# A change to a kernel

A Trainium2 kernel in raw Bass. Each change is traced through the code before it is run; then its result is given, and at the end why.

## The inputs

From the reference program:

~~~python
D_MODEL = 1024
BATCH = 1
SEQ = 512
DEPTH = 1
DEC_BATCH = 8
DEC_SEQ = 4
PAST_LEN = 4096
PAGE_SIZE = 128
D_MIX = D_MODEL
D_CONV = D_MIX // 2
CONV_GROUPS = 8
CONV_W = 3
D_MLSTM = D_MIX - D_CONV
MLSTM_HEADS = 4
MLSTM_DH = D_MLSTM // MLSTM_HEADS
MLSTM_CHUNK = 64
D_IN = 3 * D_CONV + 4 * D_MLSTM + 2 * MLSTM_HEADS
PEER_HEADS = 8
PEER_NKEYS = 128
PEER_NEXP = PEER_NKEYS * PEER_NKEYS
PEER_DKEY = 256
PEER_DHALF = PEER_DKEY // 2
PEER_TOPK = 16
PEER_BLOCK = 256
EPS = 1e-6
kernel_name = "hybrid_conv_mlstm_peer_adaln_step"
_drawn_inputs = setup_inputs
def setup_inputs(seed: int = 0) -> dict:
    key = jax.random.key(seed)
    ks = jax.random.split(key, 32)
    nrm = jax.random.normal
    f32 = jnp.float32
    D = D_MODEL
    return {
        "x_prompt": nrm(ks[0], (BATCH, SEQ, D), f32),
        "x_sample": nrm(ks[1], (DEC_BATCH, DEC_SEQ, D), f32),
        "c_prompt": nrm(ks[2], (BATCH, D), f32),
        "c_sample": nrm(ks[3], (DEC_BATCH, D), f32),
        "state_conv": 0.5 * nrm(ks[4], (DEPTH, DEC_BATCH, CONV_W - 1, D_CONV), f32),
        "state_mlstm_C": 0.1 * nrm(ks[5], (DEPTH, DEC_BATCH, MLSTM_HEADS, MLSTM_DH, MLSTM_DH), f32),
        "state_mlstm_n": 0.1 * nrm(ks[6], (DEPTH, DEC_BATCH, MLSTM_HEADS, MLSTM_DH), f32),
        "state_mlstm_m": 0.5 * nrm(ks[7], (DEPTH, DEC_BATCH, MLSTM_HEADS), f32),
        "w_mod": 0.5 * D ** -0.5 * nrm(ks[8], (DEPTH, D, 6 * D), f32),
        "b_mod": 0.02 * nrm(ks[9], (DEPTH, 6 * D), f32),
        "g_mix": 1.0 + 0.02 * nrm(ks[10], (DEPTH, D), f32),
        "w_in": D ** -0.5 * nrm(ks[11], (DEPTH, D, D_IN), f32),
        "w_conv": CONV_W ** -0.5 * nrm(ks[12], (DEPTH, CONV_W, D_CONV), f32),
        "b_i": 0.1 * nrm(ks[13], (DEPTH, MLSTM_HEADS), f32),
        "b_f": jnp.linspace(3.0, 6.0, MLSTM_HEADS, dtype=f32)[None, :] + 0.1 * nrm(ks[14], (DEPTH, MLSTM_HEADS), f32),
        "g_conv": 1.0 + 0.02 * nrm(ks[15], (DEPTH, D_CONV), f32),
        "g_mlstm": 1.0 + 0.02 * nrm(ks[16], (DEPTH, D_MLSTM), f32),
        "w_out": D_MIX ** -0.5 * nrm(ks[17], (DEPTH, D_MIX, D), f32),
        "g_ffn": 1.0 + 0.02 * nrm(ks[18], (DEPTH, D), f32),
        "w_pq": D ** -0.5 * nrm(ks[19], (DEPTH, D, PEER_HEADS * PEER_DKEY), f32),
        "sub_keys": PEER_DHALF ** -0.5 * nrm(ks[20], (DEPTH, 2, PEER_HEADS, PEER_NKEYS, PEER_DHALF), f32),
        "u_tab": D ** -0.5 * nrm(ks[21], (DEPTH, PEER_NEXP, D), f32),
        "v_tab": nrm(ks[22], (DEPTH, PEER_NEXP, D), f32),
        "g_final": 1.0 + 0.02 * nrm(ks[23], (D,), f32),
    }
def setup_inputs(seed=0):
    import zlib
    import numpy as np
    out = dict(_drawn_inputs(seed))
    spreads = {}
    factors = {'g_conv': 50.509, 'g_mlstm': 50.652, 'g_final': 25.113, 'g_ffn': 14.475}
    for name, (base, spread) in spreads.items():
        noise = np.random.default_rng([zlib.crc32(name.encode()), seed]).standard_normal(out[name].shape)
        drawn = base * np.exp(spread * noise) if base else spread * noise
        out[name] = __import__('jax').numpy.asarray(drawn.astype(out[name].dtype))
    for name, factor in factors.items():
        out[name] = (out[name] * factor).astype(out[name].dtype)
    return out
~~~

## The kernel

This version passes the check below. Parts that the changes do not touch are left out, as marked.

~~~python
from contextlib import ExitStack
import concourse.bass as bass
from concourse import mybir
F32 = mybir.dt.float32
F32R = mybir.dt.float32r
U32 = mybir.dt.uint32
ALU = mybir.AluOpType
ACT = mybir.ActivationFunctionType
AXX = mybir.AxisListType.X
P = 128
D = 1024
KT = D // P
TP = 512
NB, NL = 8, 4
TS = NB * NL
T = TP + TS
HF = T // 2
NH = 4
DH = 128
DC = 512
CT = DC // P
NSEQ = 1 + NB
# ... lines 23 to 26 left out
NMA, NMS, NMOD = 8, 20, 24
PAIR_AFTER = {n: NMA + i for i, n in enumerate((1, 2, 3, 5, 6, 7, 9, 10, 11, 13, 14, 15))}
NQ, NC, NOUT, NPQ = 16, 12, KT, HP
U_CONV = 1 + NQ
U_OUT = U_CONV + NC
U_PQ = U_OUT + NOUT
NU = U_PQ + NPQ
RAW = 6
TABS = 4
GR = 32 + NH
# ... lines 37 to 41 left out
for _name, _n in (("g_mix", KT), ("g_ffn", KT), ("g_final", KT), ("g_conv", CT), ("g_mlstm", NH),
                  ("w_conv", 3 * CT), ("b_mod", 6 * KT)):
# ... lines 44 to 60 left out
UG = 6
NIT = 2 * P
L2_DOTS = 10
# ... lines 64 to 78 stand in the diff
AT_UNIT = {i: p for p, (kind, i, u) in enumerate(STREAM) if kind == "unit"}
N_YT = NCH + 121
S_YX = 122
# ... lines 82 to 96 left out
def build(nc, a, o):
    with ExitStack() as ctx:
        base, top = 17408, 229344
        ctx.enter_context(nc.sbuf_tensor("arena", [P, (top - 16512) // 4 - 8], F32))
        def at(name, shape, offset, dt=F32):
            n = 4
            for s in shape[1:]:
                n *= s
            assert base <= offset and offset + n <= top and offset % 32 == 0, (name, offset, n)
            return nc.alloc_sbuf_tensor_at(name, shape, dt, offset=offset)
        pos = [base]
        def keep(name, shape, dt=F32):
# ... lines 109 to 111 left out
            t = at(name, shape, pos[0], dt)
            pos[0] += -(-n // 32) * 32
            return t
        xT = keep("xT", [P, KT, T])
        mod = keep("mod", [P, 6 * KT, NSEQ])
        amod = keep("amod", [P, 2, KT, NSEQ])
# ... lines 118 to 123 left out
        bmask = keep("bmask", [TS, NB])
        sel = keep("sel", [NH, NH, P])
        eps = keep("eps", [P, 1])
        idle = keep("idle", [P, 2])
# ... lines 128 to 133 stand in the diff
        R0 = pos[0]
        MIX_AT = R0
        RAW_AT = R0 + 23392
# ... lines 137 to 142 left out
        TAIL = C_AT + 17408 + 8224 + 768
# ... lines 144 to 155 left out
        xc = at("xc", [P, CT, T], C_AT)
        bg = at("bg", [P, CT, T], C_AT + 8704)
        up = at("up", [P, CT, 2 + TP], C_AT + 17408)
        us = at("us", [P, CT, NB, 2 + NL], C_AT + 17408 + 8224)
# ... lines 160 to 171 left out
        bselr = at("bselr", [GR, NH, P], TAIL + 6 * 2176 + 256 + 2048, F32R)
        cp = at("cp", [P, CT, 2], WS_AT + 16384)
        cs = at("cs", [P, CT, NB, 2], WS_AT + 16384 + 32)
        grp = at("grp", [GR, T], TAIL + 2176)
        erow = at("erow", [GR, T], TAIL + 2 * 2176)
        drow = at("drow", [GR, T], TAIL + 3 * 2176)
        grHi = at("grHi", [GR, T], C_AT + 17408 + 2 * 2176, F32R)
        grLo = at("grLo", [GR, T], C_AT + 17408 + 3 * 2176, F32R)
# ... lines 180 to 188 left out
        ktok = mix("ktok", [P, NH + 1, DH])
        vtok = mix("vtok", [P, NH + 1, DH])
        vw = mix("vw", [P, NH, DH + 1])
        er = mix("er", [P, EW + TS])
        vsw = mix("vsw", [TS, DH])
        vsm = mix("vsm", [TS, NB, DH])
        csb = mix("csb", [P, NB, DH])
        cst = mix("cst", [P, NH, DH])
        wsm = mix("wsm", [TS, NB])
        npo = mix("npo", [P, NH])
        n0 = mix("n0", [P, NH, NB])
        at_ = TAIL + 6 * 2176 + 256
        wib = at("wib", [P, NH, TS + NB], at_)
# ... lines 202 to 204 left out
        nso = at("nso", [P, NH, NB], at_ + 1824)
        bsel = at("bsel", [8, CT, P], MIX_AT)
        c2 = at("c2", [P, KT, 2 * NSEQ], MIX_AT + 2048, F32R)
# ... lines 208 to 213 stand in the diff
        sc = at("sc", [P, NST, HP, NKEY], Z_AT)
        qT = at("qT", [P, 2, T], Z_AT + 40960)
# ... lines 216 to 264 left out
        ps = ctx.enter_context(nc.psum_tensor("ps", [P, 8, 512], F32))
        def pair(n):
            s = 0 if U_CONV <= n < U_OUT else 2 * (n % 2)
# ... lines 268 to 277 left out
            return (0, 1, 6, 7)[n % 4]
        def sem(name):
# ... lines 280 to 286 stand in the diff
        s_sq = sem("square_ready")
        s_ssq = sem("square_added")
# ... lines 289 to 292 left out
        s_modr = sem("mod_rows_ready")
# ... lines 294 to 305 left out
        s_ev = sem("projection_evacuated")
# ... lines 307 to 326 left out
        s_den = sem("denominator_done")
        s_drow = sem("denominator_rows_ready")
# ... lines 329 to 335 left out
        s_hm = sem("head_output_ready")
        s_vw = sem("weighted_values_ready")
        s_stp = sem("state_product_done")
        s_stc = sem("state_ready")
# ... lines 340 to 343 left out
        s_y = sem("mixer_normed")
# ... lines 345 to 379 left out
        s_dch = sem("vector_chain")
# ... lines 381 to 385 left out
            def link(ins):
                n[0] += 1
                ins.then_inc(s, 1)
                eng.wait_ge(s, n[0])
# ... lines 390 to 396 left out
        def over(ap, n):
            return ap.unsqueeze(len(ap.shape)).broadcast_to(list(ap.shape) + [n])
        block = ctx.enter_context(nc.Block())
# ... lines 400 to 405 stand in the diff
                    if kind == "unit":
                        sp.wait_ge(s_wlo, i + 1)
                    elif NMA <= i < NMS:
                        sp.wait_ge(s_mlo, 2 * (i - NMA) + u + 1)
                    else:
                        sp.wait_ge(s_modp, i + 1)
# ... lines 412 to 419 stand in the diff
            sp.dma_start(n0[:], a["n0"]).then_inc(s_n0, 16)
# ... lines 421 to 427 stand in the diff
                sp.wait_ge(s_stc, h + 1)
                sp.dma_start(o["C_s"][:, h], csb[:]).then_inc(s_out, 16)
                if h + 1 < NH:
                    sp.wait_ge(s_out, 16 * (h + 1))
                    sp.dma_start(csb[:], a["C0"][:, h + 1]).then_inc(s_c0, 16)
            sp.dma_start(o["C_p"], cst[:]).then_inc(s_out, 16)
            sp.dma_start(o["n_p"], npo[:]).then_inc(s_out, 16)
            sp.dma_start(o["n_s"], nso[:]).then_inc(s_out, 16)
            sp.dma_start(o["m"], mout).then_inc(s_out, 16)
            sp.wait_ge(s_convout, 1)
            sp.dma_start(o["conv_p"], cp[:]).then_inc(s_out, 16)
            sp.dma_start(o["conv_s"], cs[:]).then_inc(s_out, 16)
            for q in range(p, AT_UNIT[U_PQ]):
                load(q)
            sp.wait_ge(s_gbc, CT + NH)
            sp.dma_start(keys[:], a["keys"]).then_inc(s_key, 16)
            for q in range(AT_UNIT[U_PQ], len(STREAM)):
                load(q)
            def table(n):
                if n >= TABS:
                    sp.wait_ge(s_tlo, n - TABS + 1)
                sp.dma_start(tab[:, n % TABS], a["tab"][n].rearrange("p (k e) -> p k e", k=KT)).then_inc(s_tab[n % TABS], 16)
            def gelu_back(c):
                if c >= 4:
                    sp.wait_ge(s_gcp, c - 3)
                sp.dma_start(gin[:, c % 4], ga_dram[c]).then_inc(s_gin[c % 4], 16)
            def gates_back(q):
                if q >= 2:
                    sp.wait_ge(s_alo, 4 * (q - 1))
                sp.dma_start(gt[:, q % 2], gt_dram[q].rearrange("p b (c t) -> p b c t", c=4)).then_inc(s_gt[q % 2], 16)
            sp.wait_ge(s_out, 160)
            for n in range(NCH - 4):
                table(n)
            sp.wait_ge(s_gst2, 16 * (NTB + 1))
            for b in range(2):
                sp.wait_ge(s_gas[b], 16 * 8)
# ... lines 464 to 471 left out
            for b in range(2):
                sp.wait_ge(s_gas[b], 16 * 65)
# ... lines 474 to 482 left out
            for k in range(KT):
                sp.wait_ge(s_yo, k + 1)
                sp.dma_start(o["y"][:, k], yo[:, k]).then_inc(s_out, 16)
            sp.wait_ge(s_out, 16 * (10 + KT))
        @block.gpsimd
        def _(pool):
# ... lines 489 to 497 left out
            link(pool.affine_select(out=bsel[:], in_=bsel[:], compare_op=ALU.is_ge, fill=0.0, base=0,
                                    pattern=[[P, CT], [1, P]], channel_multiplier=-64))
            pool.affine_select(out=bsel[:], in_=bsel[:], compare_op=ALU.is_ge, fill=0.0, base=63,
                               pattern=[[-P, CT], [-1, P]], channel_multiplier=64)
            pool.affine_select(out=ident[:], in_=ident[:], compare_op=ALU.not_equal, fill=1.0, base=0,
                               pattern=[[-1, P]], channel_multiplier=1)
            for q in range(2):
                link(pool.affine_select(out=id2[:], in_=id2[:], compare_op=ALU.not_equal, fill=1.0, base=-q * NSEQ,
                                        pattern=[[-1, NSEQ]], channel_multiplier=1))
# ... lines 507 to 510 left out
            link(pool.affine_select(out=bmask[:], in_=bmask[:], compare_op=ALU.is_ge, fill=0.0, base=0,
                                    pattern=[[-NL, NB]], channel_multiplier=1))
            pool.affine_select(out=bmask[:], in_=bmask[:], compare_op=ALU.is_ge, fill=0.0, base=NL - 1,
                               pattern=[[NL, NB]], channel_multiplier=-1)
            link(pool.affine_select(out=smask[:], in_=smask[:], compare_op=ALU.is_ge, fill=0.0, base=0,
                                    pattern=[[-NL, NB], [0, NL]], channel_multiplier=1))
            pool.affine_select(out=smask[:], in_=smask[:], compare_op=ALU.is_ge, fill=0.0, base=0,
                               pattern=[[1, TS]], channel_multiplier=-1).then_inc(s_const, 1)
            for p, (kind, i, u) in enumerate(STREAM):
                if kind == "unit":
# ... lines 521 to 523 left out
                elif NMA <= i < NMS:
                    pool.wait_ge(s_mhi, 2 * (i - NMA) + u + 1)
                    if i > NMA:
# ... lines 527 to 544 left out
        def _(pe):
            mm = nc.tensor.matmul
            def square_sum(r):
                pe.wait_ge(s_ssq, KT * (r + 1))
                for h in range(2):
                    last = mm(ps[:, 4 + h, 0:HF], ones[:], rs[:, h * HF:(h + 1) * HF], start=True, stop=True)
                last.then_inc(s_nrm, 1)
            def unit(n, free, made=None):
                pe.wait_ge(s_wlo, n + 1)
                if free:
                    pe.wait_ge(s_ev, free)
                for k in range(KT):
# ... lines 557 to 559 left out
                    for w, x, first, end in ((lo, hHi, k == 0, False), (hi, hHi, False, False),
                                             (hi, hLo, False, k == KT - 1)):
                        for h in range(2):
                            last = mm(pair(n)[:, h], w, x[:, k, h * HF:(h + 1) * HF], start=first, stop=end)
                last.then_inc(s_pj, 1)
# ... lines 565 to 577 stand in the diff
                for k in range(KT):
                    last = mm(ps[0:NSEQ, mod_bank(m), 0:2 * P], cT[:, k, :], raw[:, p:p + 2, k, :], start=(k == 0), stop=(k == KT - 1))
                last.then_inc(s_modp, 1)
            def mod_rows_split(m):
                pe.wait_ge(s_mlo, 2 * (m - NMA + 1))
                pe.wait_ge(s_modr, m - 1)
                for k in range(KT):
                    for w in (mLo, mHi[:, m % 2]):
                        last = mm(ps[0:2 * NSEQ, mod_bank(m), 0:2 * P], c2[:, k, :], w[:, :, k, :],
                                  start=(k == 0 and w is mLo), stop=(k == KT - 1 and w is not mLo))
                last.then_inc(s_modp, 1)
            def mod_columns(m):
                bank, c = (6 if m < NMA // 2 else 2, 18 * (m % 4)) if m < NMA else (7, 18 * (m - (NMA if m < NMS else NMS)))
                pe.wait_ge(s_modr, m + 1)
                for u in range(2):
                    if NMA <= m < NMS:
# ... lines 594 to 600 stand in the diff
            pe.wait_ge(s_silu, 1)
            for m in range(NMA):
# ... lines 603 to 609 stand in the diff
            pe.wait_ge(s_c2, 1)
            for n in range(1, U_CONV):
                unit(n, max(n - 1, 0))
                m = PAIR_AFTER.get(n - 1)
                if m is not None:
                    mod_columns(m)
                m = PAIR_AFTER.get(n)
                if m is not None:
                    mod_rows_split(m)
                if n == 13:
                    pe.wait_ge(s_rows, 1)
                    pe.wait_ge(s_rowx, 1)
                    for h in range(NH):
                        mm(ps[:, 6, 40 * h:40 * h + TS + NB], sel[:, h, :], small[:, 10:50], start=True, stop=True)
                    for w, src in enumerate((row_r, row_li)):
                        for i in range(NH + 1):
                            m = P if i < NH else TS
                            c = 160 + (w * (NH + 1) + i) * NH
                            last = nc.tensor.transpose(ps[0:m, 6, c:c + NH], src[0:NH, i * P:i * P + m], ident[0:NH, 0:NH])
                    last.then_inc(s_col, 1)
# ... lines 630 to 635 stand in the diff
                    for q in range(2):
                        last = mm(ps[0:GR, q, 0:HF], fsel[:, src, :], sq[:, slot, q * HF:(q + 1) * HF],
                                  start=(slot == 0), stop=(slot == 1))
                last.then_inc(s_gst, 1)
            for h in range(NH):
                if h == 0:
                    pe.wait_ge(s_ev, U_CONV)
                    pe.wait_ge(s_colc, 1)
                else:
                    pe.wait_ge(s_stc, h)
# ... lines 646 to 650 left out
                mm(ps[:, 6, :], sel[:, h, :], row_m[:, 0:TP], start=True, stop=True)
                mm(ps[:, 5, 320:320 + TS], sel[:, h, :], row_m[:, TP:T], start=True, stop=True).then_inc(s_bc, 1)
                conv_unit(AFTER_T[h])
                pe.wait_ge(s_tokc, h + 1)
                pe.wait_ge(s_er, h + 1)
                for i, (b, c) in enumerate(((3, 0), (4, 0), (5, 0), (4, 384))):
                    mm(ps[:, b, c:c + TP - i * P], zk[:, h, i * P:(i + 1) * P], zq[:, h, i * P:TP], start=True, stop=True)
                mm(ps[0:TS, 5, 256:256 + TS], zk[:, h, TP:T], zq[:, h, TP:T], start=True, stop=True).then_inc(s_sp, 1)
                if h:
                    pe.wait_ge(s_ev, AFTER_T[h] + 1)
# ... lines 661 to 666 stand in the diff
                       start=(i == 0), stop=(i == NH - 1))
                pe.wait_ge(s_c0, 16 * (h + 1))
                pe.wait_ge(s_qn, 1)
                for b in range(NB):
                    mm(ps[:, 2, 256 + b * NL:256 + (b + 1) * NL], csb[:, b, :], qwi[:, h, b * NL:(b + 1) * NL],
                       start=(b == 0), stop=False)
                mm(ps[:, 2, 256:256 + TS], vtok[0:TS, NH, :], er[0:TS, EW:EW + TS], start=False, stop=True).then_inc(s_num, 1)
                if h == 0:
                    pe.wait_ge(s_mods, 1)
                for i in range(NH):
                    mm(ps[0:GR, 7, i * P:TP], dsel[:, h, :], er[:, EOFF[i]:EOFF[i] + TP - i * P],
                       start=(h == 0 and i == 0), stop=(h == NH - 1 and i == NH - 1))
# ... lines 679 to 697 stand in the diff
                rows = slice(0, 8) if i < CT else slice(32, GR)
                for x in (grHi, grLo):
                    for h in range(2):
                        last = mm(bcast_pair(i)[:, h], bselr[rows, i % 4, :], x[rows, h * HF:(h + 1) * HF],
                                  start=(x is grHi), stop=(x is grLo))
# ... lines 703 to 716 stand in the diff
                unit(n, n - 1, 2 * KT if j == 0 else None)
            def key_scores(j):
                pe.wait_ge(s_ev, U_PQ + j + 1)
# ... lines 720 to 724 left out
                for i, t0 in enumerate(STILES):
                    last = mm(ps[:, b + i // 4, i % 4 * P:(i % 4 + 1) * P], qT[:, j % 2, t0:t0 + P], keys[:, j, :],
# ... lines 727 to 736 left out
            for k in range(KT):
                for x in (hHi, hLo):
                    last = mm(h_rows[:, k * P:(k + 1) * P], x[:, k, TD:T], identR[:], start=(x is hHi), stop=(x is hLo))
            last.then_inc(s_hr, 1)
            def product(n, hi_in, lo_in, bank):
                pe.wait_ge(s_tlo, n + 1)
                for k in range(KT):
                    hi, lo = tHi[:, n % SPL, k, :], tLo[:, n % SPL, k, :]
                    for w, x, first, end in ((lo, hi_in, k == 0, False), (hi, hi_in, False, False),
                                             (hi, lo_in, False, k == KT - 1)):
                        last = mm(ps[:, bank, 0:TD], w, x[:, k, 0:TD], start=first, stop=end)
                last.then_inc(s_prod, 1)
            def gate_product(st):
# ... lines 750 to 752 left out
                for t in range(STEP_TOK):
                    out = ps[:, 4 + t // 4, t % 4 * P:(t % 4 + 1) * P]
                    last = mm(out, oh2[:, st % 2, t, :], w1[:, st % 2, t, :], start=True, stop=True)
# ... lines 756 to 782 left out
        def _(act):
            link = linker(act, s_ach)
            f = nc.scalar.activation
            def square(r, k):
                if r:
                    act.wait_ge(s_x1, KT * (r - 1) + k + 1)
                if k >= 2 or r:
                    act.wait_ge(s_ssq, KT * r + k - 1)
                f(sq[:, k % 2], xT[:, k], ACT.Square).then_inc(s_sq, 1)
# ... lines 792 to 794 left out
            def hi_part(n):
                if n >= NU:
                    return
                p = AT_UNIT[n]
                act.wait_ge(s_raw[p % RAW], 16 * (p // RAW + 1))
                if n >= 2:
                    act.wait_ge(s_pj, n - 1)
                nc.scalar.copy(wHi[:, n % 2], raw[:, p % RAW]).then_inc(s_whi, 1)
# ... lines 803 to 805 left out
            def h_hi(r, k):
                act.wait_ge(s_xn, KT * r + k + 1)
                f(hHi[:, k, 0:TP], hf[:, k, 0:TP], ACT.Identity, bias=mod[:, 3 * r * KT + k, 0:1]).then_inc(s_hhi, 1)
            def evacuate(n, out, func=ACT.Identity, scale=1.0):
                act.wait_ge(s_pj, n + 1)
                f(out.rearrange("p (h t) -> p h t", h=2), pair(n), func, scale=scale).then_inc(s_ev, 1)
            act.sem_inc(s_gelu, 2)
            act.wait_ge(s_cond, 16)
# ... lines 814 to 823 stand in the diff
                    return
                if m >= NMA + 2:
                    act.wait_ge(s_modp, m - 1)
                for u in range(2):
# ... lines 828 to 852 stand in the diff
            for n in range(1, U_CONV):
                kind, i = (n - 1) // 4, (n - 1) % 4
# ... lines 855 to 862 stand in the diff
                    f(row_t[:], row_t[:], ACT.Ln, bias=1.0).then_inc(s_rowe, 1)
                if n == 9:
# ... lines 865 to 868 left out
                if n == 14:
                    act.wait_ge(s_col, 1)
                    f(wib[:].rearrange("p h c -> p (h c)"), ps[:, 6, 0:NH * (TS + NB)], ACT.Identity)
                    rows = ps[:, 6, 160:200].rearrange("p (w i h) -> p w i h", w=2, h=NH)
                    f(rcol[:, :, 0:NH, :], rows[:, :, 0:NH, :], ACT.Identity)
                    f(rcol[0:TS, :, NH, :], rows[0:TS, :, NH, :], ACT.Identity).then_inc(s_colc, 1)
            def conv_out(n):
                if n is None:
                    return
                i, kind = (n - U_CONV) // 3, (n - U_CONV) % 3
                if kind == 1:
# ... lines 880 to 882 left out
                    f(us[:, i, :, 2:2 + NL], ps[:, 1, TP - HF:HF].rearrange("p (b l) -> p b l", l=NL),
                      ACT.Identity).then_inc(s_ev, 1)
                else:
                    evacuate(n, (xc if kind == 0 else bg)[:, i])
                hi_part(n + 2)
            def group_squares(i):
# ... lines 889 to 892 left out
                act.wait_ge(s_hm, i + 1)
                f(sq[:, 1], zq[:, i], ACT.Square).then_inc(s_gsq, 1)
            for h in range(NH):
                act.wait_ge(s_tok, h + 1)
                if h:
                    act.wait_ge(s_stp, h)
                f(ktok[:, 0:NH, :], ps[:, 3, :].rearrange("p (i d) -> p i d", i=NH), ACT.Identity)
                f(vtok[:, 0:NH, :], ps[:, 4, :].rearrange("p (i d) -> p i d", i=NH), ACT.Identity)
                f(ktok[0:TS, NH, :], ps[0:TS, 2, 0:P], ACT.Identity)
# ... lines 902 to 906 left out
                f(er[0:TS, EW:EW + TS], er[0:TS, EW:EW + TS], ACT.Exp, scale=-1.0).then_inc(s_ex, 1)
                conv_out(AFTER_T[h])
# ... lines 909 to 914 stand in the diff
            f(drow[32:GR], drow[32:GR], ACT.Square, scale=EPS ** 0.5).then_inc(s_dsq, 1)
            act.wait_ge(s_gsum, 1)
# ... lines 917 to 919 left out
            for k in range(KT):
                act.wait_ge(s_y, k + 1)
                nc.scalar.copy(hHi[:, k], (xc if k < CT else zq)[:, k % 4]).then_inc(s_hhi, 1)
            for n in range(U_OUT, U_PQ):
                k = n - U_OUT
# ... lines 925 to 944 stand in the diff
            def gelu_copy(c):
                act.wait_ge(s_gin[c % 4], 16 * (c // 4 + 1))
# ... lines 947 to 958 left out
            for j in range(HP):
                evacuate(U_PQ + j, qT[:, j % 2])
                hi_part(U_PQ + j + 2)
# ... lines 962 to 1013 left out
            for k in range(KT):
                square(2, k)
            rms(2)
        @block.vector
        def _(v):
            link = linker(v, s_dch)
            tt, tsc, stt = nc.vector.tensor_tensor, nc.vector.tensor_scalar, nc.vector.scalar_tensor_tensor
            def add_square(r, k):
# ... lines 1022 to 1024 left out
                else:
                    v.wait_ge(s_ssq, KT * r + k)
                    tt(rs[:], rs[:], sq[:, k % 2], ALU.add).then_inc(s_ssq, 1)
            def sample_mod(r, func, m):
                hs = smp(hf[:, :, TP:T])
                return tt(hs, hs, over(m, NL), func)
            def norm_tile(r, k):
                stt(hf[:, k, 0:TP], xT[:, k, 0:TP], amod[:, r, k, 0:1], rs[:, 0:TP], ALU.mult, ALU.mult).then_inc(s_xn, 1)
            def lo_tile(r, k):
                v.wait_ge(s_hhi, (2 * KT if r else 0) + k + 1)
                stt(hLo[:, k, 0:TP], hf[:, k, 0:TP], mod[:, 3 * r * KT + k, 0:1], hHi[:, k, 0:TP].bitcast(F32),
                    ALU.add, ALU.subtract).then_inc(s_hlo, 1)
            def make_h(r):
                v.wait_ge(s_rms, r + 1)
                link(nc.vector.reciprocal(rs[:], rs[:]))
                link(tt(hf[:, :, TP:T], xT[:, :, TP:T], rs[:, TP:T].unsqueeze(1).broadcast_to([P, KT, TS]), ALU.mult))
                if r == 0:
                    v.wait_ge(s_modt, NMA // 2)
                    mod_part(KT, 2 * KT, 6, 0)
                    link(stt(amod[:, 0], mod[:, KT:2 * KT], 1.0, over(span("g_mix"), NSEQ), ALU.add, ALU.mult))
                link(sample_mod(r, ALU.mult, amod[:, r, :, 1:NSEQ]))
                if r == 0:
                    for k in range(KT):
                        norm_tile(r, k)
                    v.wait_ge(s_modt, NMA)
                    mod_part(0, KT, 2, 0)
                sample_mod(r, ALU.add, mod[:, 3 * r * KT:(3 * r + 1) * KT, 1:NSEQ]).then_inc(s_smp, 1)
# ... lines 1052 to 1060 left out
            def mod_part(k0, k1, bank, c):
                link(tt(mod[:, k0:k1], ps[:, bank, c:c + (k1 - k0) * NSEQ].rearrange("p (k s) -> p k s", s=NSEQ),
                        over(vec[:, VEC["b_mod"][0] + k0:VEC["b_mod"][0] + k1], NSEQ), ALU.add))
# ... lines 1064 to 1066 left out
            for i in range(CT):
                for q in range(2):
                    nc.vector.memset(fsel[64 * q:64 * q + 64, i, 2 * i + q:2 * i + q + 1], 1.0 / 64)
            for h in range(NH):
                nc.vector.memset(fsel[:, CT + h, 32 + h:33 + h], 1.0 / DH)
# ... lines 1072 to 1074 left out
            nc.vector.tensor_copy(bselr[32:GR], sel[:])
            link(nc.vector.tensor_copy(bselr[0:8], bsel[:]))
            v.wait_ge(s_silu, 1)
# ... lines 1078 to 1087 stand in the diff
            v.wait_ge(s_ev, 1)
            link(nc.vector.tensor_copy(row_lf[:], row_li[32:32 + NH, :]))
            tsc(row_li[0:NH], row_li[0:NH], gbias[:, 0:1], None, ALU.add)
            link(tsc(row_lf[:], row_lf[:], gbias[:, 1:2], None, ALU.add))
# ... lines 1092 to 1094 left out
            link(nc.vector.tensor_tensor_scan(row_b[:], row_z, row_lf[:], 0.0, ALU.mult, ALU.add))
# ... lines 1096 to 1101 left out
            link(nc.vector.tensor_tensor_scan(row_m[:], row_z, row_t[:], 0.0, ALU.add, ALU.max))
# ... lines 1103 to 1105 left out
            link(tt(row_t[:], row_b[:], row_m[:], ALU.add))
            nc.vector.tensor_copy(mout[:, 0:1], row_t[:, TP - 1:TP])
            nc.vector.tensor_copy(mout[:, 1:NSEQ], row_t[:, TP:T].rearrange("p (b l) -> p b l", l=NL)[:, :, NL - 1])
            tsc(row_li[0:NH, 0:TP], row_r[:, 0:TP], row_m[:, TP - 1:TP], None, ALU.subtract)
            tt(row_li[0:NH, TP:T].rearrange("p (b l) -> p b l", l=NL), rsm, over(ml, NL), ALU.subtract)
            tt(wold, m0, ml, ALU.subtract)
            tt(wi.rearrange("p (b l) -> p b l", l=NL), over(m0, NL), ms, ALU.subtract).then_inc(s_rows, 1)
            gv = grp[:].rearrange("p (h t) -> p h t", h=2)
            v.wait_ge(s_rowx, 1)
            nc.vector.memset(drow[:], 0.0)
            nc.vector.tensor_copy(erow[32:GR], row_t[:])
            link(nc.vector.memset(grp[:], EPS))
            link(nc.vector.memset(grp[32:GR], 0.0))
            v.wait_ge(s_n0, 16)
            v.wait_ge(s_colc, 1)
            link(tt(qwi[:], zq[:, :, TP:T], wib[:, :, 0:TS], ALU.mult))
            tt(smp(qn[:]), smp(qwi[:]), over(n0[:], NL), ALU.mult).then_inc(s_qn, 1)
            v.wait_ge(s_modt, NMS)
            mod_part(2 * KT, 5 * KT, 7, 0)
            nc.vector.memset(up[:, :, 0:2], 0.0)
            link(stt(amod[:, 1], mod[:, 4 * KT:5 * KT], 1.0, over(span("g_ffn"), NSEQ), ALU.add, ALU.mult))
            v.sem_inc(s_mods, 1)
            def conv(i):
                v.wait_ge(s_ev, U_CONV + 3 * (i + 1))
                if i == 0:
                    v.wait_ge(s_state, 16)
                yp, ys = xc[:, i, 0:TP], xc[:, i, TP:T].rearrange("p (b l) -> p b l", l=NL)
                tt(up[:, i, 2:2 + TP], up[:, i, 2:2 + TP], yp, ALU.mult)
                link(tt(us[:, i, :, 2:2 + NL], us[:, i, :, 2:2 + NL], ys, ALU.mult))
                for j in range(3):
                    w = col("w_conv", j * CT + i)
                    if j == 0:
                        tsc(yp, up[:, i, j:j + TP], w, None, ALU.mult)
                        last = tsc(ys, us[:, i, :, j:j + NL], w, None, ALU.mult)
                    else:
                        stt(yp, up[:, i, j:j + TP], w, yp, ALU.mult, ALU.add)
# ... lines 1142 to 1147 stand in the diff
                v.sem_inc(s_gacc, 1)
            for h in range(NH):
                if h:
# ... lines 1151 to 1158 left out
                if h:
                    v.wait_ge(s_stp, h)
                tt(vw[:, :, 0:DH], vtok[:, 0:NH, :], over(rcol[:, 1, 0:NH, h], DH), ALU.mult)
                nc.vector.tensor_copy(vw[:, :, DH], rcol[:, 1, 0:NH, h])
# ... lines 1163 to 1168 stand in the diff
                    last = tt(er[:, c:c + P], er[:, c:c + P], cmask[:], ALU.mult)
                link(tt(er[0:TS, EW:EW + TS], er[0:TS, EW:EW + TS], smask[:], ALU.mult))
                if h:
                    group_add(h - 1)
                v.wait_ge(s_sp, h + 1)
                for i, (b, c) in enumerate(((3, 0), (4, 0), (5, 0), (4, 384))):
                    e = er[:, EOFF[i]:EOFF[i] + TP - i * P]
# ... lines 1176 to 1182 stand in the diff
                tt(zq[:, h, 0:TP], ps[:, 6, :], zo[:, h, 0:TP], ALU.mult)
# ... lines 1184 to 1198 stand in the diff
            link(stt(dsm, dsm, -1.0, dsm, ALU.mult, ALU.max))
            tt(dsm, erow[32:GR, TP:T], dsm, ALU.max)
            stt(dp, ps[32:GR, 7, :], -1.0, dp, ALU.mult, ALU.max).then_inc(s_drow, 1)
            group_add(NH - 1)
            v.wait_ge(s_dsq, 1)
            tt(grp[32:GR], grp[32:GR], drow[32:GR], ALU.add).then_inc(s_gsum, 1)
# ... lines 1205 to 1208 left out
            def mixer_lo(k):
                v.wait_ge(s_hhi, KT + k + 1)
                tt(hLo[:, k], (xc if k < CT else zq)[:, k % 4], hHi[:, k].bitcast(F32), ALU.subtract).then_inc(s_hlo, 1)
            for i in range(CT + NH):
                v.wait_ge(s_gbc, i + 1)
                y = (xc if i < CT else zq)[:, i % 4].rearrange("p (h t) -> p h t", h=2)
                stt(y, y, col("g_conv", i) if i < CT else col("g_mlstm", i - CT), bcast_pair(i),
                    ALU.mult, ALU.mult).then_inc(s_y, 1)
# ... lines 1217 to 1219 left out
            for k in range(KT):
                v.wait_ge(s_ev, U_OUT + k + 1)
                xs = xT[:, k, TP:T].rearrange("p (b l) -> p b l", l=NL)
                ms_ = hf[:, k, TP:T].rearrange("p (b l) -> p b l", l=NL)
# ... lines 1224 to 1229 stand in the diff
            v.wait_ge(s_x1, KT)
            make_h(1)
# ... lines 1232 to 1236 left out
            def row_add(q):
# ... lines 1238 to 1241 left out
                else:
                    v.wait_ge(s_item, q)
                    stt(y_rows, ug[:, slot], act_s[:, k:k + 1], y_rows, ALU.mult, ALU.add).then_inc(s_item, 1)
            def sparse(until):
                while items[0] < until:
# ... lines 1247 to 1257 left out
            v.wait_ge(s_modt, NMOD)
# ... lines 1259 to 1277 left out
            for i in range(NST):
# ... lines 1279 to 1285 left out
                tt(cand[:, :, 0:16], halves[:, :, 0, 0:1].broadcast_to([P, PH, PK]), halves[:, :, 1, :], ALU.add)
                link(tt(cand[:, :, 16:RAGGED].rearrange("p h (a b) -> p h a b", b=8), over(halves[:, :, 0, 1:PK], 8),
                        halves[:, :, 1, 0:8].unsqueeze(2).broadcast_to([P, PH, PK - 1, 8]), ALU.add))
# ... lines 1289 to 1306 left out
                tt(best[:, 0, i, :].rearrange("p (h k) -> p h k", k=PK), tcur[:], over(tcur[:, :, 0], PK),
# ... lines 1308 to 1313 left out
                link(stt(pabf[:, 1], pabf[:, 0], -8.0, pabf[:, 1], ALU.mult, ALU.add))
# ... lines 1315 to 1326 left out
                if i == 0:
                    stt(eidx[:], best[:, 1, 0, :], float(NKEY), best[:, 2, 0, :], ALU.mult, ALU.add).then_inc(s_eidx, 1)
# ... lines 1329 to 1333 left out
            tt(w_, w_, over(ssum[:], PK), ALU.mult).then_inc(s_best, 1)
# ... lines 1335 to 1345 left out
            def one_hots(st):
# ... lines 1347 to 1354 left out
                tt(w1[:, st % 2], oh1[:], over(g_cols[:, at_], P), ALU.mult).then_inc(s_oh, 1)
# ... lines 1356 to 1374 left out
            def flush(s):
# ... lines 1376 to 1379 left out
                stt(xT[:, k, 0:TD], ps[:, late_bank(s), 0:TD], mod[:, 5 * KT + k, 0:1], xT[:, k, 0:TD],
                    ALU.mult, ALU.add).then_inc(s_flush, 1)
# ... lines 1382 to 1412 left out
            for k in range(KT):
                stt(yo[:, k], xT[:, k], col("g_final", k), rs[:], ALU.mult, ALU.mult).then_inc(s_yo, 1)
def kernel(**inputs):
# ... lines 1416 to 1427 left out
    conv = units(w_in[:, 0:3 * DC]).reshape(3, CT, P, KT, P)[[0, 2, 1]].transpose(1, 0, 2, 3, 4).reshape(NC, P, KT, P)
    unit = np.concatenate([units(gates), units(w_in[:, 3 * DC:3584]), conv, units(i["w_out"][0]), units(i["w_pq"][0])])
# ... lines 1430 to 1463 left out
~~~

## The check

Each version is built for the chip and then run in the instruction-level simulator with its race detector on. The run must end, and the outputs must be finite and agree with the reference within bounds. A version can fail by a data race, a semaphore race, a deadlock, NaN or inf, wrong values, a read of memory that it has not written, or a refusal by the build. The simulator fills memory that was never written with NaN and refuses most reads of bytes that still belong to an earlier tile.

## Change 1, to the kernel above

~~~diff
--- before.py
+++ after.py
@@ -64,15 +64,17 @@
 N_SHUF = 56
 G_FIRST, G_SPAN = 57, 60
 N_GELU = NCH + 20
-AFTER_T, AFTER_S, AFTER_D, AFTER_ST = ([17, 21, 24, 27], [18, 22, 25, 28], [19, None, None, None], [20, 23, 26, None])
+AFTER_T, AFTER_S, AFTER_D, AFTER_ST = ([17, 21, 24, 28], [18, 22, 25, None], [19, None, 26, None], [20, 23, 27, None])
 def weight_stream():
     order = [("mod", m, u) for m in range(NMA) for u in range(2)] + [("unit", 0, 0)]
     for n in range(1, U_CONV):
         order.append(("unit", n, 0))
         if n in PAIR_AFTER:
             order += [("mod", PAIR_AFTER[n], 0), ("mod", PAIR_AFTER[n], 1)]
-    order += [("unit", n, 0) for n in range(U_CONV, U_PQ + 1)]
-    order += [("mod", m, u) for m in range(NMS, NMOD) for u in range(2)]
+    order += [("unit", n, 0) for n in range(U_CONV, U_OUT + 1)]
+    order += [("mod", m, u) for m in range(NMS, NMS + 2) for u in range(2)]
+    order += [("unit", n, 0) for n in range(U_OUT + 1, U_PQ + 1)]
+    order += [("mod", m, u) for m in range(NMS + 2, NMOD) for u in range(2)]
     return order + [("unit", n, 0) for n in range(U_PQ + 1, NU)]
 STREAM = weight_stream()
 AT_MOD = {(i, u): p for p, (kind, i, u) in enumerate(STREAM) if kind == "mod"}
@@ -128,6 +130,7 @@
         cT = keep("cT", [P, KT, NSEQ])
         pos_sq = pos[0]
         sq = keep("sq", [P, 2, T])
+        pos_rs = pos[0]
         rs = keep("rs", [P, T])
         fsel = keep("fsel", [P, CT + NH, GR])
         dsel = keep("dsel", [P, NH, GR])
@@ -208,6 +211,7 @@
         ident2 = at("ident2", [2 * NSEQ, NSEQ], MIX_AT + 2048 + 576)
         id2 = at("id2", [2 * NSEQ, NSEQ], Z_AT + 4096)
         mrow = at("mrow", [NSEQ, 2, 2 * P], Z_AT)
+        mrow3 = at("mrow3", [NSEQ, 2, 2 * P], pos_rs)
         mrow2 = at("mrow2", [2 * NSEQ, 2, 2 * P], pos_sq)
         mHi = at("mHi", [P, 2, 2, KT, P], C_AT, F32R)
         mLo = at("mLo", [P, 2, KT, P], C_AT + 16384, F32R)
@@ -280,7 +284,7 @@
             return ctx.enter_context(nc.semaphore(name))
         s_vec = sem("small_inputs_landed")
         s_cond = sem("conditions_landed")
-        s_x = sem("x_landed")
+        s_x = [sem(f"x_landed{i}") for i in range(KT // 2)]
         s_const = sem("constants_ready")
         s_raw = [sem(f"raw_landed{i}") for i in range(RAW)]
         s_silu = sem("silu_ready")
@@ -400,6 +404,8 @@
         @block.sync
         def _(sp):
             sp.dma_start(cT[:], a["cT"]).then_inc(s_cond, 16)
+            for k in range(0, KT, 2):
+                sp.dma_start(xT[:, k:k + 2], a["xT"][:, k:k + 2]).then_inc(s_x[k // 2], 16)
             def load(p):
                 if p >= RAW:
                     kind, i, u = STREAM[p - RAW]
@@ -412,8 +418,7 @@
                 sp.dma_start(raw[:, p % RAW], a["w"][p]).then_inc(s_raw[p % RAW], 16)
             for p in range(AT_UNIT[1]):
                 load(p)
-                if p == 1:
-                    sp.dma_start(xT[:], a["xT"]).then_inc(s_x, 16)
+                if p == 5:
                     sp.dma_start(vec[:], a["vecs"]).then_inc(s_vec, 16)
                     sp.dma_start(small[:, 0:10], a["rows"]).then_inc(s_vec, 16)
             sp.dma_start(us[:, :, :, 0:2], a["sconv"]).then_inc(s_state, 16)
@@ -421,7 +426,7 @@
             sp.dma_start(csb[:], a["C0"][:, 0]).then_inc(s_c0, 16)
             p = AT_UNIT[1]
             for h in range(NH):
-                until = AT_UNIT[[26, 29, 32, 35][h]]
+                until = [AT_UNIT[26], AT_UNIT[29], AT_UNIT[31], AT_UNIT[33]][h]
                 for q in range(p, until):
                     load(q)
                 p = until
@@ -565,13 +570,13 @@
             def mod_bank(m):
                 if m < NMA:
                     return m % 2
-                return 4 + m % 2 if m < NMS else 6
+                return 4 + m % 2 if m < NMS else (0, 1, 6, 6)[m - NMS]
             def mod_rows(m):
                 p = AT_MOD[m, 0] % RAW
                 for u in range(2):
                     q = AT_MOD[m, u]
                     pe.wait_ge(s_raw[q % RAW], 16 * (q // RAW + 1))
-                if m >= NMS:
+                if m == NMOD - 1:
                     pe.wait_ge(s_modr, m)
                 elif m >= 2:
                     pe.wait_ge(s_modr, m - 1)
@@ -594,7 +599,8 @@
                         last = mm(ps[:, bank, c + NSEQ * u:c + NSEQ * (u + 1)], mrow2[:, m % 2, u * P:(u + 1) * P], ident2[:],
                                   start=True, stop=True)
                     else:
-                        last = mm(ps[:, bank, c + NSEQ * u:c + NSEQ * (u + 1)], mrow[:, m % 2, u * P:(u + 1) * P],
+                        rows = mrow3 if m in (NMS, NMS + 1) else mrow
+                        last = mm(ps[:, bank, c + NSEQ * u:c + NSEQ * (u + 1)], rows[:, m % 2, u * P:(u + 1) * P],
                                   ident[0:NSEQ, 0:NSEQ], start=True, stop=True)
                 last.then_inc(s_modt, 1)
             pe.wait_ge(s_const, 2)
@@ -603,7 +609,7 @@
                 mod_rows(m)
                 if m:
                     mod_columns(m - 1)
-                if m == NMA - 3:
+                if m == 2:
                     square_sum(0)
             mod_columns(NMA - 1)
             unit(0, 0, 0)
@@ -630,6 +636,15 @@
             def conv_unit(n):
                 if n is not None:
                     unit(n, n)
+            def state_product(h, small_bank, banks):
+                pe.wait_ge(s_vw, h + 1)
+                pe.wait_ge(s_hm, h + 1)
+                for i in range(NH):
+                    mm(ps[:, small_bank, 0:DH + 1], ktok[:, i, :], vw[:, i, :], start=(i == 0), stop=(i == NH - 1))
+                mm(ps[:, small_bank, 136:136 + NB], ktok[0:TS, NH, :], wsm[:], start=True, stop=True)
+                for i, b in enumerate(banks):
+                    last = mm(ps[:, b, :], ktok[0:TS, NH, :], vsm[:, 4 * i:4 * i + 4, :], start=True, stop=True)
+                last.then_inc(s_stp, 1)
             def group_sum(i):
                 pe.wait_ge(s_gsq, i + 1)
                 for slot, src in ((0, i), (1, CT + i)):
@@ -661,6 +676,9 @@
                     group_sum(h - 1)
                     pe.wait_ge(s_gacc, h)
                 conv_unit(AFTER_S[h])
+                if h == NH - 1:
+                    mod_rows(NMS)
+                    mod_rows(NMS + 1)
                 pe.wait_ge(s_p, h + 1)
                 for i in range(NH):
                     mm(ps[:, 6, i * P:TP], vtok[:, i, :], er[:, EOFF[i]:EOFF[i] + TP - i * P],
@@ -679,19 +697,16 @@
                 mm(ps[0:GR, 5, 288:288 + TS], dsel[:, h, :], qn[:, h, :], start=True, stop=False)
                 mm(ps[0:GR, 5, 288:288 + TS], dsel[0:TS, h, :], er[0:TS, EW:EW + TS], start=False, stop=True).then_inc(s_den, 1)
                 conv_unit(AFTER_D[h])
-                pe.wait_ge(s_vw, h + 1)
-                pe.wait_ge(s_hm, h + 1)
-                for i in range(NH):
-                    mm(ps[:, 2, 0:DH + 1], ktok[:, i, :], vw[:, i, :], start=(i == 0), stop=(i == NH - 1))
-                mm(ps[:, 2, 136:136 + NB], ktok[0:TS, NH, :], wsm[:], start=True, stop=True)
-                for i, b in enumerate((3, 4)):
-                    last = mm(ps[:, b, :], ktok[0:TS, NH, :], vsm[:, 4 * i:4 * i + 4, :], start=True, stop=True)
-                last.then_inc(s_stp, 1)
+                if h == NH - 1:
+                    pe.wait_ge(s_modr, NMS + 2)
+                    group_sum(NH - 1)
+                if h < NH - 1:
+                    state_product(h, 2, (3, 4))
                 conv_unit(AFTER_ST[h])
-            pe.wait_ge(s_ev, U_OUT)
-            group_sum(NH - 1)
+            pe.wait_ge(s_drow, 1)
+            mod_columns(NMS)
+            mod_columns(NMS + 1)
             pe.wait_ge(s_glo, 1)
-            pe.wait_ge(s_stc, NH)
             for i in range(CT + NH):
                 if i >= 4:
                     pe.wait_ge(s_y, i - 1)
@@ -703,14 +718,14 @@
                 last.then_inc(s_gbc, 1)
             for n in range(U_OUT, U_PQ):
                 unit(n, max(n - 1, U_OUT), KT if n == U_OUT else None)
-            mod_rows(NMS)
-            mod_rows(NMS + 1)
-            mod_columns(NMS)
+                if n == U_OUT:
+                    pe.wait_ge(s_y, CT + NH)
+                    state_product(NH - 1, 6, (4, 5))
+            pe.wait_ge(s_stc, NH)
+            mod_rows(NMS + 2)
             square_sum(1)
-            mod_rows(NMS + 2)
-            mod_columns(NMS + 1)
+            mod_columns(NMS + 2)
             mod_rows(NMS + 3)
-            mod_columns(NMS + 2)
             mod_columns(NMS + 3)
             def query(j):
                 n = U_PQ + j
@@ -814,10 +829,10 @@
             f(cT[:], cT[:], ACT.Silu).then_inc(s_silu, 1)
             def mod_rows_out(m):
                 act.wait_ge(s_modp, m + 1)
-                if m >= 2:
+                if m >= 2 and m not in (NMS, NMS + 1):
                     act.wait_ge(s_modt, m - 1)
-                rows, n = (mrow2, 2 * NSEQ) if NMA <= m < NMS else (mrow, NSEQ)
-                b = m % 2 if m < NMA else 4 + m % 2 if m < NMS else 6
+                rows, n = (mrow2, 2 * NSEQ) if NMA <= m < NMS else (mrow3 if m in (NMS, NMS + 1) else mrow, NSEQ)
+                b = m % 2 if m < NMA else 4 + m % 2 if m < NMS else (0, 1, 6, 6)[m - NMS]
                 f(rows[:, m % 2], ps[0:n, b, 0:2 * P], ACT.Identity).then_inc(s_modr, 1)
             def mod_hi(m):
                 if m >= NMS:
@@ -828,25 +843,23 @@
                     p = AT_MOD[m, u]
                     act.wait_ge(s_raw[p % RAW], 16 * (p // RAW + 1))
                     nc.scalar.copy(mHi[:, m % 2, u], raw[:, p % RAW]).then_inc(s_mhi, 1)
+            for k in range(KT):
+                act.wait_ge(s_x[k // 2], 16)
+                square(0, k)
             for m in range(NMA):
                 mod_rows_out(m)
-                if m == 0:
-                    act.wait_ge(s_x, 16)
-                if m < KT // 2:
-                    square(0, 2 * m)
-                    square(0, 2 * m + 1)
-                if m == NMA - 3:
+                if m == 1:
                     act.wait_ge(s_const, 2)
                     rms(0)
                 if m == NMA - 2:
                     hi_part(0)
+                    hi_part(1)
             h_hi_samples(0)
             for k in range(KT):
                 h_hi(0, k)
-                if k == 3:
-                    hi_part(1)
             act.wait_ge(s_hlo, KT)
             mod_hi(NMA)
+            mod_hi(NMA + 1)
             evacuate(0, row_li[:])
             hi_part(2)
             dest = (zq, zk, zv, zo)
@@ -855,8 +868,9 @@
                 evacuate(n, dest[kind][:, i], ACT.Sigmoid if kind == 3 else ACT.Identity, DH ** -0.5 if kind == 1 else 1.0)
                 hi_part(n + 2)
                 if n in PAIR_AFTER:
-                    mod_hi(PAIR_AFTER[n] + 1)
                     mod_rows_out(PAIR_AFTER[n])
+                    if PAIR_AFTER[n] + 2 < NMS:
+                        mod_hi(PAIR_AFTER[n] + 2)
                 if n == 4:
                     act.wait_ge(s_rowa, 1)
                     link(f(row_t[:], row_t[:], ACT.Exp))
@@ -909,6 +923,9 @@
                 conv_out(AFTER_S[h])
                 conv_out(AFTER_D[h])
                 conv_out(AFTER_ST[h])
+                if h == NH - 1:
+                    mod_rows_out(NMS)
+                    mod_rows_out(NMS + 1)
             f(idle[:, 0:1], eps[:], ACT.Sqrt)
             group_squares(NH - 1)
             act.wait_ge(s_drow, 1)
@@ -925,20 +942,15 @@
                 evacuate(n, hf[:, k])
                 if k:
                     square(1, k - 1)
-                if n + 2 <= U_PQ:
-                    hi_part(n + 2)
+                hi_part(n + 2)
             square(1, KT - 1)
-            mod_rows_out(NMS)
-            mod_rows_out(NMS + 1)
             rms(1)
+            mod_rows_out(NMS + 2)
             h_hi_samples(1)
             for k in range(KT):
                 h_hi(1, k)
                 if k == 1:
-                    mod_rows_out(NMS + 2)
-                if k == 5:
                     mod_rows_out(NMS + 3)
-            hi_part(U_PQ + 1)
             def t_hi(n):
                 act.wait_ge(s_tab[n % TABS], 16 * (n // TABS + 1))
                 nc.scalar.copy(tHi[:, n % SPL], tab[:, n % TABS]).then_inc(s_thi, 1)
@@ -1078,10 +1090,11 @@
             nc.vector.tensor_copy(ident2[:], id2[:])
             link(nc.vector.tensor_copy(c2[:, :, 0:NSEQ], cT[:]))
             tt(c2[:, :, NSEQ:], cT[:], c2[:, :, 0:NSEQ].bitcast(F32), ALU.subtract).then_inc(s_c2, 1)
-            v.wait_ge(s_x, 16)
-            v.wait_ge(s_vec, 32)
             for k in range(KT):
                 add_square(0, k)
+            v.wait_ge(s_vec, 32)
+            for i in range(KT // 2):
+                v.wait_ge(s_x[i], 16)
             make_h(0)
             link(nc.vector.memset(row_z, 1.0))
             nc.vector.memset(row_z[:, TP:T].rearrange("p (b l) -> p b l", l=NL)[:, :, 0:1], 0.0)
@@ -1142,6 +1155,15 @@
                         last = stt(ys, us[:, i, :, j:j + NL], w, ys, ALU.mult, ALU.add)
                     link(last)
                 tt(xc[:, i], xc[:, i], bg[:, i], ALU.mult).then_inc(s_conv, 1)
+            def state_update(h, small_bank, banks):
+                tt(nso[:, h], n0[:, h], wib[:, h, TS:TS + NB], ALU.mult)
+                link(tt(csb[:], csb[:], over(wib[:, h, TS:TS + NB], DH), ALU.mult))
+                v.wait_ge(s_stp, h + 1)
+                tt(csb[:, 0:4], csb[:, 0:4], ps[:, banks[0], :].rearrange("p (b d) -> p b d", b=4), ALU.add)
+                nc.vector.tensor_copy(cst[:, h], ps[:, small_bank, 0:DH])
+                nc.vector.tensor_copy(npo[:, h:h + 1], ps[:, small_bank, DH:DH + 1])
+                tt(nso[:, h], nso[:, h], ps[:, small_bank, 136:136 + NB], ALU.add)
+                tt(csb[:, 4:8], csb[:, 4:8], ps[:, banks[1], :].rearrange("p (b d) -> p b d", b=4), ALU.add).then_inc(s_stc, 1)
             def group_add(i):
                 v.wait_ge(s_gst, i + 1)
                 link(tt(gv, gv, ps[0:GR, 0:2, 0:HF], ALU.add))
@@ -1163,6 +1185,8 @@
                 tsc(wsm[:], bmask[:], rcol[0:TS, 1, NH, h:h + 1], None, ALU.mult)
                 link(tsc(vsw[:], vtok[0:TS, NH, :], rcol[0:TS, 1, NH, h:h + 1], None, ALU.mult))
                 tt(vsm[:], vsw[:].unsqueeze(1).broadcast_to([TS, NB, DH]), over(bmask[:], DH), ALU.mult).then_inc(s_vw, 1)
+                if h == NH - 1:
+                    conv(h)
                 v.wait_ge(s_ex, h + 1)
                 for i in range(NH):
                     c = EOFF[i]
@@ -1176,7 +1200,6 @@
                     tt(e, e, ps[:, b, c:c + TP - i * P], ALU.mult)
                 tt(er[0:TS, EW:EW + TS], er[0:TS, EW:EW + TS], ps[0:TS, 5, 256:256 + TS], ALU.mult).then_inc(s_p, 1)
                 if h == NH - 1:
-                    conv(h)
                     nc.vector.tensor_copy(cp[:], up[:, :, TP:TP + 2])
                     nc.vector.tensor_copy(cs[:], us[:, :, :, NL:NL + 2]).then_inc(s_convout, 1)
                 v.wait_ge(s_num, h + 1)
@@ -1184,15 +1207,8 @@
                 tt(zq[:, h, TP:T], ps[:, 2, 256:256 + TS], zo[:, h, TP:T], ALU.mult).then_inc(s_hm, 1)
                 v.wait_ge(s_den, h + 1)
                 tt(drow[32:GR, TP:T], drow[32:GR, TP:T], ps[32:GR, 5, 288:288 + TS], ALU.add)
-                tt(nso[:, h], n0[:, h], wib[:, h, TS:TS + NB], ALU.mult)
-                link(tt(csb[:], csb[:], over(wib[:, h, TS:TS + NB], DH), ALU.mult))
-                v.wait_ge(s_stp, h + 1)
-                tt(csb[:, 0:4], csb[:, 0:4], ps[:, 3, :].rearrange("p (b d) -> p b d", b=4), ALU.add)
-                nc.vector.tensor_copy(cst[:, h], ps[:, 2, 0:DH])
-                nc.vector.tensor_copy(npo[:, h:h + 1], ps[:, 2, DH:DH + 1])
-                tt(nso[:, h], nso[:, h], ps[:, 2, 136:136 + NB], ALU.add)
-                tt(csb[:, 4:8], csb[:, 4:8], ps[:, 4, :].rearrange("p (b d) -> p b d", b=4), ALU.add).then_inc(s_stc, 1)
                 if h < NH - 1:
+                    state_update(h, 2, (3, 4))
                     conv(h)
             dp, dsm = drow[32:GR, 0:TP], drow[32:GR, TP:T]
             tt(dp, erow[32:GR, 0:TP], ps[32:GR, 7, :], ALU.max)
@@ -1224,6 +1240,8 @@
                 stt(xT[:, k, 0:TP], hf[:, k, 0:TP], mod[:, 2 * KT + k, 0:1], xT[:, k, 0:TP], ALU.mult, ALU.add)
                 link(tt(ms_, ms_, over(mod[:, 2 * KT + k, 1:NSEQ], NL), ALU.mult))
                 tt(xs, xs, ms_, ALU.add).then_inc(s_x1, 1)
+                if k == 1:
+                    state_update(NH - 1, 6, (4, 5))
                 if k:
                     add_square(1, k - 1)
             add_square(1, KT - 1)
~~~

### Trace

1. Hunks in order.
- AFTER lists: units 17 to 28 regrouped. Stream: mods 20, 21 now follow unit 29; mods 22, 23 follow unit 37.
- `mrow3` at `pos_rs`, aliasing `rs`.
- `s_x` becomes four semaphores; x is loaded first, vec and rows at p == 5.
- SP `until`: units 26, 29, 31, 33.
- `mod_bank`: (0, 1, 6, 6) for m = 20..23; the `s_modr` wait in `mod_rows` changes.
- `mod_columns` reads `mrow3` for 20, 21; bank 7 unchanged.
- `square_sum(0)` at m == 2.
- `state_product` becomes a function; for h = 3 it uses banks 6, (4, 5) after unit 29.
- `mod_rows(20)`, `(21)` inside h = 3; `group_sum(3)` earlier; `mod_columns(20)`, `(21)` before the group broadcasts.
- ACT: squares first, `rms(0)` at m == 1, `mod_hi` one pair further ahead, `hi_part(38)` inside the output loop.
- DVE: `state_update`; conv(3) before `s_ex`; the h = 3 update at output k == 1.

2. Start. ACT waits `s_x[k // 2]` and squares; DVE adds on `s_sq`, then waits all four x semaphores before reading xT itself. PE at m = 2 has issued rows 0..2 and columns 0, 1, needing `s_modr` 2. ACT supplies both before `rms(0)`. No cycle. The vec loads come before load 6's first wait, so `s_vec` 32 arrives.

3. Stream positions: mods 0..7 at 0..15, unit 0 at 16, units 1..16 with pairs at 17..56, units 17..29 at 57..69, mod 20 at 70, 71, mod 21 at 72, 73, units 30..37 at 74..81, mods 22, 23 at 82..85, unit 38 at 86. RAW is 6.
`mod_hi(9)` needs position 22, whose load waits on unit 0's low part: ready. After n = 1, `mod_hi(10)` needs 25, waiting on mod 8's low part: ready. After n = 7, `mod_hi(15)` needs 42, waiting on unit 8 (position 36), whose `hi_part(8)` ran at n = 6. The mHi slot is guarded by `s_modp` m − 1, already reached.

4. Could SP stall in the head loop?
- h = 0 loads to 65; 65 waits for unit 19's low part, whose high part follows unit 17.
- h = 1 loads to 68; 68 waits for unit 22, high part after unit 20.
- h = 2 loads to 74; 74 waits for unit 28, high part after unit 26, which is AFTER_D[2] and precedes the third state product.
- h = 3 loads 75, 76; 76 waits `s_modp` 21 from `mod_rows(20)`, whose data at 70, 71 was loaded at h = 2.
SP then waits `s_stc` 4, which DVE gives after `s_ev` 31. That needs units 29, 30 (positions 69, 74). ACT's `hi_part(32)` needs 76, loaded; `hi_part(33)` needs 77, after `s_stc` 4. No cycle shows.

5. conv(3) waits `s_ev` 29. Unit 28 is AFTER_T[3]; ACT increments `s_ex` and then evacuates 28. DVE has already given `s_vw` and needs nothing later. The printed order closes that.

6. Banks 0 and 1 at h = 3: PE waits `s_ev` 29 and `s_gacc` 3 before `mod_rows(20)`, `(21)`. Before `group_sum(3)` it waits `s_modr` 22, so ACT has read both. `group_sum(3)` also needs `s_hm` 4 through `s_gsq`, which follows the issued num product.

7. `mrow3` is 2 × 256 × 4 = 2048 bytes, inside the 2176 of `rs`. ACT writes it long after make_h(0). The next write of `rs` printed is `add_square(1, 0)`, after unit 29, itself after `mod_columns(21)` on PE. Ordered.

8. What holds the results of `mod_columns(20)` and `(21)`? The bank expression gives bank 7, c = 18·(m − 20): columns 0..17 and 18..35. `pe.wait_ge(s_drow, 1)` shows DVE finished reading the denominators there, so the write is safe. The columns for 22, 23 land at 36..71, and DVE takes the last KT × NSEQ = 72 columns only past `v.wait_ge(s_modt, NMOD)`, after the output projection. No earlier evacuation is added by the diff. So bank 7 columns 0..35 must survive broadcasts, output units, `state_product(3)` and `square_sum(1)`.

9. Do the broadcasts touch bank 7? The body of `bcast_pair` is left out, but the loop constrains it. Items 0..3 have no wait; only `if i >= 4: pe.wait_ge(s_y, i - 1)`. Each item writes two halves of HF = 272 fp32 columns. Two halves need 544 columns against the bank's 512, and the PSUM page of the Trainium skill limits one matmul output to one bank. Four unguarded items therefore need eight separate banks, or item 2 or 3 would overwrite values DVE had not yet multiplied. So all eight banks, 7 included, are in the map. Item 4 waiting for item 2, item 5 for item 3, fits a final alternation over two pairs; `state_product(3)` on 4, 5, 6 waiting `s_y` 8 agrees with those being 4 to 7.

10. Which columns? The offset inside `bcast_pair` is not printed. The projections evacuate a pair as halves of HF, and `square_sum` writes `0:HF`. If the broadcast does likewise, columns 0..271 of bank 7 are overwritten. The matmul has `start=(x is grHi)`; the PSUM page says such a first matmul overwrites its output. Columns 0..35 then hold broadcast scale factors. Before the change `mod_columns(20)` ran after the whole output projection, so no broadcast came between.

11. Would that be a race? Both writers are PE matmuls, which complete in program order by the TensorE page, and the DVE reads follow `s_modt`. Everything is ordered and finite. The damage is in `mod[:, 5 * KT + k]` for the first four k, the gates `flush` multiplies into xT, which enters y directly.

12. The rest. Unit 29 uses banks 2, 3 and unit 30 banks 0, 1; `state_product(3)` on 6, 4, 5 follows all `s_y`. ktok, vw, vsm, csb lie in the MIX area; SP loads `keys` only after `s_stc` 4. `mod_rows(22)` and `square_sum(1)` follow `s_stc` 4 as well, so banks 6, 4, 5 are free. `mod_rows(23)` waits `s_modr` 23 on bank 6. `hi_part(38)` needs position 86, whose load waits only for unit 36's low part, and `s_pj` 37, given. `s_out` still reaches 160.

13. Weighing: synchronisation traces clean at every printed place. The one fault is the life of bank 7 columns 0..35, written before eight broadcasts that must span all eight banks, and read only at the end. The column offset is the single unprinted fact. Forecast: the run ends, with finite y that differs from the reference.

Verdict before the run: it gives wrong values (chance of passing: 14 in 100).

### Result

The version failed with a data race.

~~~text
RaceCondition: Single-core race (core 0)
READ(drow_93) without proper synchronization with prior op WRITE(drow_93) which is DVE instruction #241, but this READ is only synchronized with DVE instructions through #236.
Prior Instruction I-16800 : DVE TensorTensor wait:S[denominator_done]>=4 out=[dt.float32@drow_93_set+17920:[[544, 4], [1, 32]]] in=[dt.float32@drow_93_set+17920:[[544, 4], [1, 32]], dt.float32@ps_set+133920:[[4096, 4], [1, 32]]] op=AluOpType.add 
Current Instruction I-16802 : DVE TensorScalarPtr out=[dt.float32@drow_93_set+17920:[[544, 4], [1, 32]]] in=[dt.float32@drow_93_set+17920:[[544, 4], [1, 32]], -1, dt.float32@drow_93_set+17920:[[544, 4], [1, 32]]] op0=AluOpType.mult reverse0=False op1=AluOpType.max reverse1=False apply_transpose=False is_tensor_scalar_addr=False is_scalar_tensor_tensor=True is_tensor_tensor_scan=False negate_second_output=False  update:S[vector_chain]++1
~~~

## Trying a fix

The message pairs two DVE instructions on `drow`. Offset 17920 is 32 * 544 + 512, so four rows from 32 and columns 512 to 543: `drow[32:GR, TP:T]`. The prior write, #241, is the `tt` after `v.wait_ge(s_den, h + 1)` at h = 3; its PSUM offset 133920 is 32 * 4096 + 5 * 512 + 288. The read is `link(stt(dsm, dsm, ...))`, covered only through #236. Before the change, `link(tt(csb[:], ...))` followed the add in every head. Moving that code into `state_update`, called there only for `h < NH - 1`, left the last head with just `tt(dp, ...)` between the two. The add itself needs a completion wait before `dsm` is read. Linking it is the nearest place, and serves every head. No other printed read loses its link: `nso`, `csb`, `up` and `us` keep theirs.

~~~diff
--- before.py
+++ after.py
@@ -1207,5 +1207,5 @@
                 tt(zq[:, h, TP:T], ps[:, 2, 256:256 + TS], zo[:, h, TP:T], ALU.mult).then_inc(s_hm, 1)
                 v.wait_ge(s_den, h + 1)
-                tt(drow[32:GR, TP:T], drow[32:GR, TP:T], ps[32:GR, 5, 288:288 + TS], ALU.add)
+                link(tt(drow[32:GR, TP:T], drow[32:GR, TP:T], ps[32:GR, 5, 288:288 + TS], ALU.add))
                 if h < NH - 1:
                     state_update(h, 2, (3, 4))
~~~

The link makes DVE wait for its own add before it reads `dsm`; the linker's count grows on both sides, so no deadlock follows. The larger risk is the fault this race may have hidden: columns 0 to 35 of bank 7, written by `mod_columns(NMS)` and `mod_columns(NMS + 1)`, must survive the group broadcasts. If `bcast_pair` starts at column 0, which is not printed, the outputs will be wrong. That keeps the odds below even. Chance of passing: 36 in 100.

The patched version gave wrong values.

~~~text
output 0 (1, 512, 1024): relative error 6.293e-01 (under 2e-2 is asked for); farthest at (0, 120, 39): -130.13259887695312 for 165.9095458984375
output 1 (8, 4, 1024): relative error 6.989e-01 (under 2e-2 is asked for); farthest at (3, 3, 337): -105.23373413085938 for 108.57283782958984
output 2 (1, 1, 2, 512): relative error 6.580e-06 (under 2e-2 is asked for); farthest at (0, 0, 0, 179): -5.403614044189453 for -5.4036641120910645
output 3 (1, 1, 4, 128, 128): relative error 7.384e-06 (under 2e-2 is asked for); farthest at (0, 0, 2, 58, 100): -1.0083811283111572 for -1.0083986520767212
output 4 (1, 1, 4, 128): relative error 3.854e-06 (under 2e-2 is asked for); farthest at (0, 0, 3, 33): -1.1613550186157227 for -1.1613465547561646
output 5 (1, 1, 4): relative error 2.221e-06 (under 2e-2 is asked for); farthest at (0, 0, 3): 3.0144028663635254 for 3.0144107341766357
[cut]
~~~

### A second try, on top of the first

The first fault is gone; another, which it hid, now shows. Outputs 0 and 1 miss by 0.63 and 0.70 while the printed convolution and mLSTM states agree. The farthest elements are features 39 and 337, both in the first four tiles. `mod_columns(NMS)` and `mod_columns(NMS + 1)` leave the gates of exactly those tiles in bank 7, columns 0 to 35, and DVE takes them only after `s_modt` reaches NMOD. Steps 8 to 10 foresaw this: four unguarded broadcasts need eight banks of 272 columns, so one likely overwrites those 36. The results must be written after the broadcasts are read and before `rs`, under `mrow3`, is reused. Behind `pe.wait_ge(s_y, CT + NH)` both hold: `add_square(1, 0)` waits for unit 31, which PE issues later.

~~~diff
--- before.py
+++ after.py
@@ -705,6 +705,4 @@
                 conv_unit(AFTER_ST[h])
             pe.wait_ge(s_drow, 1)
-            mod_columns(NMS)
-            mod_columns(NMS + 1)
             pe.wait_ge(s_glo, 1)
             for i in range(CT + NH):
@@ -721,4 +719,6 @@
                 if n == U_OUT:
                     pe.wait_ge(s_y, CT + NH)
+                    mod_columns(NMS)
+                    mod_columns(NMS + 1)
                     state_product(NH - 1, 6, (4, 5))
             pe.wait_ge(s_stc, NH)
~~~

After `s_y` 8 DVE has read every broadcast, and the output units use banks 0 to 3, `state_product` 6, 4, 5 and `square_sum(1)` 4, 5, so bank 7 keeps its columns. `s_modr` 22 came earlier, and ACT needs `s_modt` 21 only for rows 22, after the output units, so no cycle appears. A left-out use of `rs` or `s_modt` between the two places is the remaining risk, with a further hidden fault; the cut list of outputs leaves some doubt. Chance of passing: 85 in 100.

The patched version passed the check.

The pass confirms both cures: the linked `drow` add and the later `mod_columns` (not run on a chip). The `link` is redundant in heads 0 to 2, where `state_update` links. The transposes give up their place before the broadcasts; `pe.wait_ge(s_drow, 1)` stays, likely unneeded. The second cause leaned on left-out `bcast_pair`. Its "waits for unit 31" is wrong: `s_ev` 31 means unit 30, still issued later.

## Why change 1 failed

Two rules decide the case. A DVE read of bytes written earlier on DVE must be covered by a semaphore wait or an explicit drain; the message shows one that is not, and `link(tt(csb[:], ...))` supplied such a wait for the `drow` add on every head before the change. And a matmul with `start=True` overwrites its output, as the PSUM page of the Trainium skill says; before the change `mod_columns(NMS)` came after all the broadcasts and the output units, so no broadcast could overwrite its results.

Harm of the race on a chip is unclear. The VectorE page says DRAIN does not make a same-engine read-after-write safe, yet it also measured that one intervening DVE op removes the stale read, and `tt(dp, ...)` intervenes here. The overwritten gates in bank 7 would be wrong on a chip too, since PE writes land in issue order.

The trace in hindsight. No step followed DVE's own reads and writes of `drow` after `v.wait_ge(s_den, h + 1)` at h = 3; step 8 only used `s_drow` for bank 7. Step 11's "Everything is ordered" holds for bank 7 and not for the whole kernel. Step 13 said that synchronisation "traces clean at every printed place" and that bank 7 was the one fault; both are false. It was assumed that moving the state block moved only its own data. Listing what the `link` inside it had covered would have shown the race.

The fault of steps 8 to 10 was real. The race stopped the first run; with that cured, the next run gave the wrong y that step 13 forecast, and moving `mod_columns(NMS)` and `mod_columns(NMS + 1)` behind `pe.wait_ge(s_y, CT + NH)` made the check pass. The column offset in `bcast_pair` is still not printed, but the runs bear out the overlap. The stream positions and semaphore values in steps 3 and 4 hold.

To carry over. When a block is moved or made conditional on one engine, list every `link` or wait inside it and the earlier same-engine writes it also covered, then check the next reader of those bytes on the path that skips the block. When a write to PSUM is moved earlier, list every later write to its bank up to the read of its results.
